# A change to a kernel

A Trainium2 kernel in raw Bass. Each change is traced through the code before it is run; then its result is given, and at the end why.

## The inputs

From the reference program:

~~~python
D_MODEL = 2048
BATCH = 1
SEQ = 512
DEPTH = 1
DEC_BATCH = 8
DEC_SEQ = 8
PAST_LEN = 2048
PAGE_SIZE = 128
ATT_HEADS = 16
ATT_HEAD_DIM = 64
D_ATT = ATT_HEADS * ATT_HEAD_DIM
Q_BLOCK = 128
D_SSM = D_MODEL
SSM_HEAD_DIM = 64
SSM_HEADS = D_SSM // SSM_HEAD_DIM
SSM_GROUPS = 8
SSM_STATE = 128
CONV_WIDTH = 4
CONV_DIM = D_SSM + 2 * SSM_GROUPS * SSM_STATE
SSD_CHUNK = 128
PEER_HEADS = 8
N_KEYS = 128
N_EXPERTS = N_KEYS * N_KEYS
PK_DIM = 256
PK_HALF = PK_DIM // 2
PK_TOPK = 16
PEER_BLOCK = 128
IN_SIZES = (D_ATT, D_ATT, D_ATT, ATT_HEADS, D_SSM, CONV_DIM, SSM_HEADS, D_MODEL, D_MODEL)
N_IN = 3 * D_ATT + ATT_HEADS + D_SSM + CONV_DIM + SSM_HEADS + 2 * D_MODEL
DEEPNORM_ALPHA = (2 * DEPTH) ** 0.25
DEEPNORM_BETA = (8 * DEPTH) ** -0.25
NORM_EPS = 1e-5
CACHE_FORGET_BIAS = 7.0
kernel_name = 'fox_mamba2_peer_hybrid_step'
~~~

The reference program's inputs, by name, type and shape:

~~~text
x_prompt: float32 [1, 512, 2048]
x_sample: float32 [8, 8, 2048]
cache_k: float32 [1, 160, 128, 16, 64]
cache_v: float32 [1, 160, 128, 16, 64]
cache_logf: float32 [1, 160, 128, 16]
state_ssm: float32 [1, 8, 32, 64, 128]
state_conv: float32 [1, 8, 3, 4096]
page_table: int32 [8, 16]
w_in: float32 [1, 2048, 13360]
b_fgate: float32 [1, 16]
conv_w: float32 [1, 4, 4096]
conv_b: float32 [1, 4096]
dt_bias: float32 [1, 32]
a_log: float32 [1, 32]
d_skip: float32 [1, 32]
ssm_norm_w: float32 [1, 2048]
w_br_att: float32 [1, 1024, 2048]
w_br_ssm: float32 [1, 2048, 2048]
w_out: float32 [1, 2048, 2048]
ln1_g: float32 [1, 2048]
ln1_b: float32 [1, 2048]
w_query: float32 [1, 2048, 2048]
sub_keys: float32 [1, 8, 2, 128, 128]
expert_u: float32 [1, 16384, 2048]
expert_v: float32 [1, 16384, 2048]
ln2_g: float32 [1, 2048]
ln2_b: float32 [1, 2048]
~~~

## The kernel

This version passes the check below. Parts that the changes do not touch are left out, as marked.

~~~python
from contextlib import ExitStack
import concourse.bass as bass
from concourse import mybir
F32 = mybir.dt.float32
F32R = mybir.dt.float32r
I32 = mybir.dt.int32
U32 = mybir.dt.uint32
ALU = mybir.AluOpType
ACT = mybir.ActivationFunctionType
AX = mybir.AxisListType.X
ds = bass.ds
P = 128
D = 2048
KT = D // P
TP, NB, TB = 512, 8, 8
TS = NB * TB
T = TP + TS
HALF = T // 2
AH, DH = 16, 64
DA = AH * DH
SH, SG, SR, SN = 32, 8, 4, 128
PAGES, PAGE = 16, 128
PH, NK, TOPK = 8, 128, 16
PICKS = PH * TOPK
# ... lines 25 to 27 left out
LOW = -3.0e38
# ... lines 29 to 31 left out
class Tools:
# ... lines 33 to 35 left out
    def pool_sem(self, name):
        return self.whole.enter_context(self.nc.semaphore(name))
    def sem(self, name):
        self.sems.append(self.ctx.enter_context(self.nc.semaphore(name)))
        return self.sems[-1]
    def run(self, stage, *args):
        self.last_ctx, self.last_sems = self.ctx, self.sems
        self.ctx, self.sems, self.held = ExitStack(), [], {}
        stage(self.nc, self, *args)
        self.last_ctx.close()
# ... lines 46 to 48 left out
    def close(self):
        with self.nc.Block() as block:
            @block.gpsimd
            def _(pool):
# ... lines 53 to 64 left out
        sb = lambda n, s, d=F32: ctx.enter_context(nc.sbuf_tensor(n, s, d))
# ... lines 66 to 76 left out
def project_and_prompt(nc, tl, io, dr, early):
# ... lines 78 to 92 left out
    with ExitStack() as ctx:
        sb = lambda n, s, d=F32: ctx.enter_context(nc.sbuf_tensor(n, s, d))
# ... lines 95 to 101 left out
        acc = ctx.enter_context(nc.psum_tensor("a_acc", [P, 8, 512], F32))
# ... lines 103 to 108 left out
        item_done = tl.sem("a_item_done")
# ... lines 110 to 170 left out
        q_out = tl.sem("d_q_out")
# ... lines 172 to 183 left out
        stage = [flat(out[:, :, :]), flat(vout[:, 0, :, :]), flat(vout[:, 1, :, :]), flat(w[:, 2:4, :])]
# ... lines 185 to 191 left out
        with nc.Block() as block:
            @block.sync
            def _(sp):
# ... lines 195 to 243 left out
            def _(pe):
# ... lines 245 to 276 left out
                def scores(r, s):
                    k, b = s // QB, s % QB
                    n = (b + 1) * P
                    if b == 0:
                        pe.wait_ge(q_out, 4 * r + k + 1)
                    if type(r) is not int or s >= 2:
                        pe.wait_ge(e_out, STEPS * r + s - 1)
                    nc.tensor.matmul(p_s[:, s % 2, 0:n], qa[:, k % 2, b * P:n], ka[:, k % 2, 0:n], start=True, stop=True).then_inc(s_out, 1)
# ... lines 285 to 330 left out
            def _(act):
# ... lines 332 to 454 left out
            def _(dve):
# ... lines 456 to 631 left out
            def _(pool):
# ... lines 633 to 689 left out
def mamba_and_samples(nc, tl, io, dr, early):
    FACN = 5 * 3 * SR
# ... lines 692 to 694 left out
    QS, VS = HQ // 4, DA // 4
    NLOAD = 16 * (1 + 4 + 1)
    CH = [(i * P, P) for i in range(4)] + [(TP, TS)]
    with ExitStack() as ctx:
        sb = lambda n, s, d=F32: ctx.enter_context(nc.sbuf_tensor(n, s, d))
# ... lines 700 to 703 left out
        tf = sb("c_tf", [P, SG, FACN])
# ... lines 705 to 745 left out
        const_in = tl.sem("c_const_in")
# ... lines 747 to 770 left out
        q_in = [tl.sem(f"e_q_in{k}") for k in range(2)]
# ... lines 772 to 774 left out
        q_out = tl.sem("e_q_out")
# ... lines 776 to 793 left out
        with nc.Block() as block:
            @block.sync
            def _(sp):
# ... lines 797 to 854 left out
            def _(pool):
# ... lines 856 to 882 left out
            def _(dve):
# ... lines 884 to 999 left out
                def outputs(b):
# ... lines 1001 to 1003 left out
                    for i in range(2):
                        tv = e_ps[:, 2, i * P:(i + 1) * P].rearrange("p (s c) -> p s c", c=QS)
# ... lines 1006 to 1057 left out
            def _(act):
# ... lines 1059 to 1100 left out
            def _(pe):
# ... lines 1102 to 1166 left out
                def scores(b, u):
                    if u == 0:
                        pe.wait_ge(sn_out, b + 1)
                        pe.wait_ge(rev_out, 1)
                    if u == 2 and b:
                        pe.wait_ge(d_out, b)
                    bank = e_ps[:, u, :]
                    for c in range(4 * u, 4 * u + 4):
                        m = PAGES * b + c
                        pe.wait_ge(k_in[m % RK], 16 * (m // RK) + 16)
                        for i in range(2):
                            for s in range(4):
                                j = 2 * s + i
                                rows = slice(QS * s, QS * s + QS)
                                last = nc.tensor.matmul(bank[rows, (c % 4) * PAGE:(c % 4 + 1) * PAGE],
                                                        qp[:, j * P + QS * s:j * P + QS * s + QS], kr[:, m % RK, j * P:(j + 1) * P],
                                                        start=(i == 0 and c % 4 == 0), stop=False, skip_group_check=True)
                        last.then_inc(k_used, 1)
                    nc.tensor.matmul(bank, sel[:, b, :], rev[:, 512 * u:512 * u + 512], start=False, stop=True,
                                     skip_group_check=True).then_inc(s_out, 1)
# ... lines 1187 to 1222 left out
                for g in range(8):
# ... lines 1224 to 1243 left out
                    values_new(g)
                    square_sums(g)
                    turn_out(g)
                    if g < 7:
                        new_scores(g + 1)
def front(nc, tl, io, dr):
    NTL = D // P
# ... lines 1251 to 1256 stand in the diff
    COLS = ((0, 2 * P), (2 * P, T))
    NX1 = COLS[1][1] - COLS[1][0]
    with ExitStack() as ctx:
        place = lambda c, n, s, d=F32: c.enter_context(nc.sbuf_tensor(n, s, d))
        sb = lambda n, s: place(ctx, n, s)
# ... lines 1262 to 1267 stand in the diff
        xal = place(ctx, "f_xal", [P, KA, T], F32R)
        xah = place(ctx, "f_xah", [P, KA, T], F32R)
        xs, = over(("f_xs", [P, KT, T]))
        x1hA, = over(("f_x1hA", [P, KT, 2 * P], F32R))
        rr, x1T = over(("f_rr", [P, 5, D]), ("f_x1T", [P, KT, T]))
        _, x1l = over(("f_rr_below", [P, 5, D]), ("f_x1l", [P, KT, T], F32R))
# ... lines 1274 to 1286 left out
        acc = ctx.enter_context(nc.psum_tensor("f_acc", [P, 8, 512], F32))
        junk = (x1T[:, :, 2 * P:3 * P], junkB)
# ... lines 1289 to 1293 left out
        const_in = tl.sem("f_const_in")
# ... lines 1295 to 1298 left out
        item_done = tl.sem("f_item_done")
# ... lines 1300 to 1318 left out
        q_out = tl.sem("f_q_out")
# ... lines 1320 to 1325 stand in the diff
        def unit(g, c, i):
# ... lines 1327 to 1332 stand in the diff
            def _(sp):
                def load_item(i):
                    if i >= RW:
                        sp.wait_ge(item_done, i - RW + 1)
                    if i < M2:
                        src = io["w_ba"][2 * i:2 * i + 2].rearrange("a p k c -> p a (k c)")
                        dst = w[:, i % RW, :].rearrange("p (a n) -> p a n", a=2)
                    elif i < O1:
                        src, dst = io["w_bs"][i - M2].rearrange("p k c -> p (k c)"), w[:, i % RW, :]
                    elif i < Q1:
                        g, c, q = out_of(i)
                        src = io["w_out"][:, 4 * q:4 * q + 4, c * 512:c * 512 + 512]
                        dst = w[:, i % RW, :].rearrange("p (k n) -> p k n", n=512)
                    else:
                        src, dst = io["w_query"][(i - Q1) % NTL].rearrange("p k n -> p (k n)"), w[:, i % RW, :]
                    sp.dma_start(dst, src).then_inc(w_in[i % RW], 16)
                def load_gate(s):
                    if s >= 4:
                        sp.wait_ge(mixed, s - 3)
                    sp.dma_start(gate[:, s % 4, :], dr["uT"][(GA0 if s < NTL else GS0) + s % NTL]).then_inc(gate_in[s % 4], 16)
# ... lines 1353 to 1364 left out
                sp.dma_start(ident[:, :], io["ident"]).then_inc(const_in, 16)
                for i in range(RW, ITEMS):
                    load_item(i)
                    if i <= M2:
                        load_gate(2 * i - 2)
# ... lines 1370 to 1375 stand in the diff
                            sp.dma_start(gb[:, b, :], io[name].to_broadcast([P, D])).then_inc(gb_in, 16)
            @block.tensor
            def _(pe):
# ... lines 1379 to 1382 left out
                def merge(step, i, half, ks, hi, lo):
                    if step >= 4:
                        pe.wait_ge(mixed, step - 3)
# ... lines 1386 to 1407 left out
                def out_piece(i):
# ... lines 1409 to 1416 left out
                    for jj, j in enumerate(GROUPS[g]):
                        n = rows_of(j)
                        for kk in range(4):
                            k = 4 * q + kk
                            hi, lo = mixH[:, k, j * P:j * P + n], mixL[:, k, j * P:j * P + n]
# ... lines 1422 to 1425 left out
                    last.then_inc(item_done, 1)
                def query(i):
                    m = i - Q1
                    g = m // NTL
                    lo, hi = COLS[g]
                    if m < 2:
                        pe.wait_ge(summed, (17, 20)[m])
                    if m >= 4:
                        pe.wait_ge(q_out, m - 3)
                    if m == 0:
                        pe.wait_ge(x1_split, 2)
                    if m == NTL:
                        pe.wait_ge(x1_split, 5)
                    for k in range(KT):
                        a, b = wh[:, i % 2, k * P:(k + 1) * P], wl[:, i % RW, k * P:(k + 1) * P]
# ... lines 1441 to 1446 stand in the diff
                        merge(2 * i, i, 0, KA, xah, xal)
                        merge(2 * i + 1, i, 1, KA, xah, xal).then_inc(item_done, 1)
                    elif i < O1:
                        merge(NTL + i - M2, i, 0, KT, xsh, xsl).then_inc(item_done, 1)
                    elif i < Q1:
                        if i == O1:
                            pe.wait_ge(const_in, 16)
                        out_piece(i)
                    else:
# ... lines 1456 to 1461 stand in the diff
                    act.wait_ge(w_in[i % RW], 16 * (i // RW) + 16)
                    if i >= 2:
                        act.wait_ge(item_done, i - 1)
                    for h in range(2):
                        nc.scalar.copy(wh[:, i % 2, h * W // 2:(h + 1) * W // 2], w[:, i % RW, h * W // 2:(h + 1) * W // 2]).then_inc(wh_out, 1)
                def split_xa(q):
                    act.wait_ge(xa_in[q], 16)
                    nc.scalar.copy(xah[:, 2 * q:2 * q + 2, :], xa[:, 2 * q:2 * q + 2, :]).then_inc(xh_out, 1)
                def split_xs(q):
                    act.wait_ge(xs_in[q], 16)
                    nc.scalar.copy(xsh[:, 4 * q:4 * q + 4, :], xs[:, 4 * q:4 * q + 4, :]).then_inc(xh_out, 1)
# ... lines 1473 to 1475 left out
                def mix_hi(n):
                    act.wait_ge(mixed, NTL + n + 1)
                    nc.scalar.copy(mixH[:, n, :], mixT[:, n, :]).then_inc(mixh_out, 1)
# ... lines 1479 to 1494 left out
                def copy_turned(m):
# ... lines 1496 to 1498 left out
                    nc.scalar.copy(x1T[:, 4 * q:4 * q + 4, j * P:j * P + n],
                                   acc[:, 6 + m % 2, :].rearrange("p (a c) -> p a c", c=P)[:, :, 0:n]).then_inc(copied, 1)
                def x1_hi_first(half):
                    act.wait_ge(tok_stored, 32)
                    act.wait_ge(copied, 8)
                    nc.scalar.copy(x1h[0][:, 8 * half:8 * half + 8, :], x1T[:, 8 * half:8 * half + 8, 0:2 * P]).then_inc(x1h_out, 1)
                def x1_hi(j):
                    n = rows_of(j)
                    act.wait_ge(copied, 4 * j + 4)
                    nc.scalar.copy(x1h[1][:, :, (j - 2) * P:(j - 2) * P + n], x1T[:, :, j * P:j * P + n]).then_inc(x1h_out, 1)
                def copy_query(m):
                    lo, hi = COLS[m // NTL]
# ... lines 1511 to 1517 stand in the diff
                    split_xa(q)
                for i in range(ITEMS):
                    if Q1 < i:
                        copy_query(i - Q1 - 1)
# ... lines 1522 to 1545 left out
                    if Q1 <= i < Q1 + 3:
                        square(2 + i - Q1)
                    if i == Q1 + 3:
                        for j in GROUPS[1]:
                            root(j)
                    if Q1 + 4 <= i < Q1 + 7:
# ... lines 1552 to 1557 stand in the diff
                v = nc.vector
                halves = lambda x: x.rearrange("p (h c) -> p h c", h=2)
                def split(i):
                    for h in range(2):
                        dve.wait_ge(wh_out, 2 * i + h + 1)
                        part = slice(h * W // 2, (h + 1) * W // 2)
                        last = v.tensor_tensor(wl[:, i % RW, part], w[:, i % RW, part], wh[:, i % 2, part], ALU.subtract)
                    last.then_inc(w_split, 1)
                def split_xa(q):
                    dve.wait_ge(xh_out, q + 1)
                    k = slice(2 * q, 2 * q + 2)
                    v.tensor_tensor(xal[:, k, :], xa[:, k, :], xah[:, k, :], ALU.subtract).then_inc(xl_out, 1)
                def split_xs(q):
                    dve.wait_ge(xh_out, 4 + q + 1)
                    k = slice(4 * q, 4 * q + 4)
                    v.tensor_tensor(xsl[:, k, :], xs[:, k, :], xsh[:, k, :], ALU.subtract).then_inc(xl_out, 1)
                def mixing(s, i):
                    n = s % NTL
                    src = acc[:, 2 * (s % 4):2 * (s % 4) + 2, 0:HALF]
                    dve.wait_ge(gate_out, s + 1)
                    dve.wait_ge(item_done, i + 1)
# ... lines 1579 to 1588 left out
                def add_residual(g, c, i, item):
# ... lines 1590 to 1596 left out
                    part = rr[0:n, j, c * 512:c * 512 + 512]
# ... lines 1598 to 1623 left out
                def x1_lo_first(half):
# ... lines 1625 to 1627 left out
                    dve.wait_ge(x1h_out, half + 1)
                    v.tensor_tensor(x1l[:, k, 0:2 * P], x1T[:, k, 0:2 * P], x1h[0][:, k, :], ALU.subtract).then_inc(x1_split, 1)
                def x1_lo(j):
                    n = rows_of(j)
                    dve.wait_ge(turned_stored[j], 16)
# ... lines 1633 to 1638 stand in the diff
                    split_xa(q)
                for i in range(ITEMS):
# ... lines 1641 to 1645 left out
                    elif O1 < i <= Q1 and out_of(i - 1)[2] == 3:
                        g, c, _ = out_of(i - 1)
# ... lines 1648 to 1674 left out
                    if i == Q1 + 3:
                        for j in GROUPS[1]:
                            rstd(j)
                    if Q1 + 4 <= i < Q1 + 10:
                        u = i - Q1 - 4
# ... lines 1680 to 1685 stand in the diff
                def store_tile(j):
                    n = rows_of(j)
                    pool.wait_ge(normed, j + 1)
                    pool.dma_start(dr["x1"][j * P:j * P + n, :], rr[0:n, j, :]).then_inc(tok_stored, 16)
# ... lines 1690 to 1694 left out
                def store_query(m):
                    lo, hi = COLS[m // NTL]
                    pool.wait_ge(q_out, m + 1)
                    pool.dma_start(dr["qT"][m % NTL, :, lo:hi], qo[:, m % 4, 0:hi - lo]).then_inc(q_stored[m % 4], 16)
                pool.wait_ge(item_done, O1)
# ... lines 1700 to 1706 left out
                for m in range(NTL):
# ... lines 1708 to 1710 left out
                    if m in (9, 11, 13):
                        store_turned((2, 3, 4)[(9, 11, 13).index(m)])
                for m in range(NTL, 2 * NTL):
                    store_query(m)
                pool.wait_ge(tok_stored, 80)
                for j in range(5):
                    pool.wait_ge(turned_stored[j], 16)
                for k in range(4):
                    pool.wait_ge(q_stored[k], 16 * 8)
def peer(nc, tl, io, dr):
    S = 2 * PH
    R = 8
    UN = 16
    ORDER = (0, 4, 1, 2, 3)
# ... lines 1725 to 1735 left out
    SCORES_AT = {1: 1, 2: 3, 3: 6, 4: 11}
# ... lines 1737 to 1740 left out
    with ExitStack() as ctx:
        sb = lambda n, s, d=F32: ctx.enter_context(nc.sbuf_tensor(n, s, d))
# ... lines 1743 to 1748 stand in the diff
        wb = sb("i_wb", [P, 2, 2, NV])
        gh = sb("i_gh", [P, 2, 2, NV], F32R)
        gl = sb("i_gl", [P, 2, 2, NV], F32R)
        tv, ti, tf, bv, bi, ba, bf, ex, ef = over(
            ("i_tv", [P, S, TOPK], F32), ("i_ti", [P, S, TOPK], U32), ("i_tf", [P, S, TOPK], F32), ("i_bv", [P, PH, TOPK], F32),
            ("i_bi", [P, PH, TOPK], U32), ("i_ba", [P, PH, TOPK], U32), ("i_bf", [P, 2, PH, TOPK], F32), ("i_ex", [P, 2, PICKS], F32),
# ... lines 1755 to 1768 stand in the diff
        vl = sb("i_vl", [P, 2, D], F32R)
        ut = sb("i_ut", [P, RU, KT * P])
# ... lines 1771 to 1777 stand in the diff
        acc = ps[:, 4:8, :].rearrange("p a n -> p (a n)")
        rest = {0: x1[:, 0, :], 4: x1[:, 1, :], 3: x1[:, 0, :], 1: x1[:, 1, :], 2: qt.rearrange("p a b -> p (a b)")}
        sums = {0: acc, 4: acc, 3: sum3[:, :], 1: ps[:, 0:4, :].rearrange("p a n -> p (a n)"), 2: acc}
        const_in = tl.sem("i_const_in")
        gb_in = tl.sem("i_gb_in")
        q_in = tl.sem("i_q_in")
        scored = tl.sem("i_scored")
        s_copied = tl.sem("i_s_copied")
        routed = tl.sem("i_routed")
        best = tl.sem("i_best")
# ... lines 1788 to 1794 stand in the diff
        h_out = tl.sem("i_h_out")
# ... lines 1796 to 1829 left out
        w_flat = dr["Wd"].rearrange("g p r n -> (g p r n)").unsqueeze(1)
        v_rows = io["expert_v"].rearrange("(g p r) d -> g r p d", p=P, r=2)
        adds_by = lambda e: 0 if e < 6 else min(PICKS, (e - 5) * 9 // 8)
        gelu_at = [5] + [4 + 16 * u * 8 // 9 for u in range(1, 8)]
# ... lines 1834 to 1857 stand in the diff
                        sp.wait_ge(gl_out, n - 1)
# ... lines 1859 to 1869 left out
                    sp.dma_start(dr["y"][j * P:j * P + n, :], rest[j][0:n, :]).then_inc(y_out, 16)
# ... lines 1871 to 1877 stand in the diff
                            gate_tiles(0)
# ... lines 1879 to 1882 left out
                for half in range(2):
                    sp.dma_start(x1[half * TS:half * TS + TS, 1, :], dr["x1"][TP:T, :]).then_inc(x1_in[1], 16)
# ... lines 1885 to 1894 left out
                for i, name in enumerate(("ln2_g", "ln2_b")):
                    sp.dma_start(gb[:, i, :], io[name].to_broadcast([P, D])).then_inc(gb_in, 16)
# ... lines 1897 to 1903 left out
                for e in range(4, NE):
# ... lines 1905 to 1909 left out
                    if e == 18:
                        sp.wait_ge(y_out, 16)
                        sp.dma_start(rest[LATE], dr["x1"][LATE * P:LATE * P + P, :]).then_inc(x1_in[0], 16)
                    if e == 22:
                        sp.wait_ge(joined, 1)
                        sp.dma_start(rest[2], dr["x1"][2 * P:3 * P, :]).then_inc(x1_last, 16)
                        store_y(4)
                    if e == 26:
                        sp.wait_ge(y_out, 32)
                        sp.dma_start(rest[1], dr["x1"][P:2 * P, :]).then_inc(x1_in[1], 16)
# ... lines 1920 to 1923 left out
            def _(pe):
# ... lines 1925 to 1936 stand in the diff
                        last.then_inc(scored, 1)
                def dense(lo, hi):
                    for e in range(8 * lo, 8 * hi):
# ... lines 1940 to 1946 left out
                        last.then_inc(e_done, 1)
# ... lines 1948 to 1954 stand in the diff
                    pe.wait_ge(vl_out, e + 1)
                    for i in range(2):
# ... lines 1957 to 1963 left out
                        if e == NE - 1:
# ... lines 1965 to 1971 stand in the diff
                    if p < 5:
                        scores(p)
# ... lines 1974 to 1976 left out
            def _(act):
# ... lines 1978 to 1991 stand in the diff
                    act.wait_ge(e_done, e + 1 + 4)
                    if e >= 4:
                        act.wait_ge(h_stored[m], 16 * (e // 4))
                    nc.scalar.copy(ho[:, m, :], p_h[:, e % 2, 0:ND]).then_inc(h_out, 1)
                    act.wait_ge(h_out, e + 1 + 2)
                    act.dma_start(dr["Ha"][e // 2, :, e % 2, :], ho[:, m, :]).then_inc(h_stored[m], 16)
                def gelus(u):
                    a, b = UN * u, UN * u + UN
                    act.wait_ge(pick_in[u % 2], 256 * (u // 2 + 1))
                    nc.scalar.activation(cf[:, SLOT[LATE], a:b], hs[:, SLOT[LATE], a:b], ACT.Gelu).then_inc(gelu_out, 1)
# ... lines 2002 to 2004 left out
                def gate_hi(n):
# ... lines 2006 to 2008 left out
                    nc.scalar.copy(gh[:, n % 2, :, :], hb[:, n % 2, :, :]).then_inc(gh_out, 1)
                def v_hi(e):
# ... lines 2011 to 2013 left out
                    nc.scalar.copy(vh[:, e % 2, :], ut[:, (e + 2) % RV, :]).then_inc(vh_out, 1)
                def square(j):
                    n, p = rows_of(j), done[j]
                    act.wait_ge(mean_out, p + 1)
                    for q in range(4):
                        act.drain()
                        last = nc.scalar.activation(junk[0:n, :], rest[j][0:n, 512 * q:512 * q + 512], ACT.Square,
                                                    bias=st[0:n, j, 1:2], accum_out=st[0:n, j, 2 + q:3 + q])
                    last.then_inc(squares, 1)
                def root(j):
# ... lines 2024 to 2030 stand in the diff
                            gate(p)
                        if p and SCORES_AT[p] == r:
                            copy_scores(p)
                    if r == 7:
                        act.wait_ge(u_dots, 1)
                        nc.scalar.activation(cf[:, SLOT[0], :], hs[:, SLOT[0], :], ACT.Gelu).then_inc(gelu_out, 1)
                    if r == 12:
                        act.wait_ge(u_dots, 2)
                        nc.scalar.activation(cf[:, SLOT[4], 0:HP], hs[:, SLOT[4], 0:HP], ACT.Gelu).then_inc(gelu_out, 1)
# ... lines 2040 to 2077 left out
            def _(dve):
# ... lines 2079 to 2096 left out
                def one_half(n, half):
                    four = [n, PH, TOPK, TOPK]
                    eq = s1[0:n, :, :].rearrange("p (h k) (a b) -> p h (k a) b", k=2, b=TOPK)
# ... lines 2100 to 2109 left out
                    tfh = tf[0:n, :, :].rearrange("p (h k) a -> p h k a", k=2)[:, :, half, :]
                    v.tensor_tensor(eq, eq, tfh.unsqueeze(2).to_broadcast(four), ALU.mult)
                    dve.drain()
                    v.tensor_reduce(ex[0:n, half, :], eq.rearrange("p h k a -> p (h k) a"), AX, ALU.add)
                    dve.drain()
                def route(p, part):
                    j, n = ORDER[p], rows_of(ORDER[p])
# ... lines 2117 to 2126 stand in the diff
                        cand = s1[0:n, :, :].rearrange("p (h k) (a b) -> p h (k a) b", k=2, b=TOPK)
                        v.tensor_tensor(cand, halves[:, :, 0, :].unsqueeze(3).to_broadcast(four),
                                        halves[:, :, 1, :].unsqueeze(2).to_broadcast(four), ALU.add)
                        dve.drain()
                    wide = lambda i: s1[0:n, 2 * i:2 * i + 2, :].rearrange("p a b -> p (a b)")
                    if part == 2:
                        top16(n, wide, 0, 4, bv, bi)
                    if part == 3:
# ... lines 2135 to 2142 stand in the diff
                        v.scalar_tensor_tensor(ef[0:n, :], ex[0:n, 0, :], float(NK), ex[0:n, 1, :], ALU.mult, ALU.add)
                        dve.drain()
                        v.tensor_copy(ei[0:n, j, :], ef[0:n, :])
                        if j in DENSE:
                            v.tensor_copy(ed[:, DENSE.index(j), :], ef[:, :])
                        if p >= 2:
                            v.tensor_scalar(hx[0:n, j, :], ef[0:n, :], float(ND if j == LATE else NV), tcol[0:n, j - 1:j], ALU.mult, ALU.add)
                        dve.drain().then_inc(routed, 1)
                    if part == 6:
                        dve.wait_ge(gate_e, p + 1)
                        v.tensor_reduce(sm[0:n, 0, :], gv, AX, ALU.add)
                        dve.drain()
                        v.reciprocal(sm[0:n, 1, :], sm[0:n, 0, :])
                        dve.drain()
                        v.tensor_tensor(gv, gv, sm[0:n, 1, :].unsqueeze(2).to_broadcast([n, PH, TOPK]), ALU.mult)
                        dve.drain().then_inc(gates_out, 1)
                def residual(j, count):
                    dve.wait_ge(x1_in[place[j]], count)
# ... lines 2161 to 2245 left out
                def hooks(c):
                    for first, i in SUMS_AT.items():
                        if first <= c < first + PH:
                            sum_gates(i, c - first)
                    for first, p in ROUTE_AT.items():
                        if first <= c < first + 6:
# ... lines 2252 to 2259 stand in the diff
                        dot(0, 8 * c + k, 8 * c + k)
# ... lines 2261 to 2321 left out
            def _(pool):
# ... lines 2323 to 2329 left out
                def scatter(s):
                    i, k = s // PICKS, s % PICKS
                    if k % TOPK == 0:
                        pool.wait_ge(gates_summed, s // TOPK + 1)
# ... lines 2334 to 2337 left out
                def scatters_by(m):
                    return 0 if m < 144 else PICKS * (m - 143) // 88 if m < 232 else min(2 * PICKS, PICKS + m - 231)
                def scatters(m):
# ... lines 2341 to 2347 stand in the diff
                pool.dma_start(ei[TS:P, 4, 0:HP], ei[0:TS, 4, HP:PICKS]).then_inc(moved, 16)
                pool.dma_start(gt[TS:P, 4, 0:HP], gt[0:TS, 4, HP:PICKS]).then_inc(moved, 16)
# ... lines 2350 to 2353 left out
                for k in range(PICKS):
                    gather(first_v[0] + k, io["expert_v"], ei[:, 0, k:k + 1])
                    scatters(first_v[0] + k)
# ... lines 2357 to 2363 stand in the diff
                    pick(k)
                for k in range(R):
                    gather(first_v[LATE] + k, io["expert_v"], ei[:, LATE, k:k + 1])
                for k in range(PICKS):
# ... lines 2368 to 2376 left out
def build(nc, io, dr):
    dr = dict(dr)
# ... lines 2379 to 2381 left out
    tl = Tools(nc, whole)
    with ExitStack() as both:
        early = Early(nc, tl, both)
        for stage in (project_and_prompt, mamba_and_samples):
            tl.run(stage, io, dr, early)
    for stage in (front, peer):
        tl.run(stage, io, dr)
    tl.close()
    whole.close()
def kernel(**inputs):
    import numpy as np
    import concourse.bacc as bacc
    from concourse import mybir as mb
    from concourse.bass_utils import run_bass_kernel_spmd as run
# ... lines 2396 to 2407 left out
    pairs = lambda w: w.reshape(SG, 2, P).transpose(0, 2, 1)
# ... lines 2409 to 2454 left out
    io = {n: nc.dram_tensor("in_" + n, w.shape, mb.dt.from_np(w.dtype), kind="ExternalInput").ap() for n, w in arrays.items()}
    dr = {n: nc.dram_tensor("out_" + n, s, F32, kind="ExternalOutput").ap() for n, s in OUTS.items()}
# ... lines 2457 to 2471 left out
~~~

## The check

Each version is built for the chip and then run in the instruction-level simulator with its race detector on. The run must end, and the outputs must be finite and agree with the reference within bounds. A version can fail by a data race, a semaphore race, a deadlock, NaN or inf, wrong values, a read of memory that it has not written, or a refusal by the build. The simulator fills memory that was never written with NaN and refuses most reads of bytes that still belong to an earlier tile.

## Change 1, to the kernel above

~~~diff
--- before.py
+++ after.py
@@ -1251,6 +1251,7 @@
     KA = DA // P
     W = KT * P
     RW = 3
+    S = 2 * PH
     M1, M2, O1, Q1 = 0, NTL // 2, NTL // 2 + NTL, NTL // 2 + 3 * NTL
     ITEMS = Q1 + 2 * NTL
     GROUPS = ((0, 1), (2, 3, 4))
@@ -1262,6 +1263,11 @@
         def over(*named):
             with ExitStack() as c:
                 return [place(c, *one) for one in named]
+        (_, qt, sk, s1, tv, ti, tf, bv, bi, ba, bf, ex, ef, _, ei, gt, iota) = over(
+            ("f_skip", [P, 1280]), ("f_qt", [P, S, P]), ("f_sk", [P, S, NK]), ("f_s1", [P, S, NK]),
+            ("f_tv", [P, S, TOPK]), ("f_ti", [P, S, TOPK], U32), ("f_tf", [P, S, TOPK]), ("f_bv", [P, PH, TOPK]),
+            ("f_bi", [P, PH, TOPK], U32), ("f_ba", [P, PH, TOPK], U32), ("f_bf", [P, 2, PH, TOPK]), ("f_ex", [P, 2, PICKS]),
+            ("f_ef", [P, PICKS]), ("f_skip2", [P, 256]), ("f_ei", [P, 5, PICKS], I32), ("f_gt", [P, 5, PICKS]), ("f_iota", [P, TOPK]))
         xa, = over(("f_xa", [P, KA, T]))
         qo, = over(("f_qo", [P, 4, NX1]))
         mixH, = over(("f_mixH", [P, KT, T], F32R))
@@ -1320,6 +1326,10 @@
         q_stored = [tl.pool_sem(f"f_q_stored{k}") for k in range(4)]
         tok_stored = tl.pool_sem("f_tok_stored")
         turned_stored = [tl.pool_sem(f"f_turned_stored{j}") for j in range(5)]
+        keys_in = tl.sem("f_keys_in")
+        iota_in = tl.sem("f_iota_in")
+        scored = tl.sem("f_scored")
+        s_copied = tl.sem("f_s_copied")
         rows_of = lambda j: TT[j][1]
         def out_bank(g, c, i):
             return 2 * (c % 2) + i if g == 0 else ((4, 5, 0), (1, 2, 3))[c % 2][i]
@@ -1327,6 +1337,8 @@
             return (0 if g == 0 else 8) + c * len(GROUPS[g]) + i
         out_of = lambda i: ((i - O1) // 16, (i - O1) // 4 % 4, (i - O1) % 4)
         TURN_AT = {i: [i - (O1 + 20)] for i in range(O1 + 20, O1 + 28)}
+        SCORES_AT = (Q1 + NTL - 2, Q1 + NTL + 1)
+        ROUTE_FROM = Q1 + NTL + 1
         TURN_AT.update({Q1 + 7 + u: [8 + 2 * u, 9 + 2 * u] for u in range(6)})
         with nc.Block() as block:
             @block.sync
@@ -1370,6 +1382,12 @@
                         load_gate(2 * i - 1)
                     elif i <= O1:
                         load_gate(NTL + i - 1 - M2)
+                    if i == Q1 + 4:
+                        sp.wait_ge(item_done, Q1)
+                        sp.dma_start(sk[:, :, :], io["keysT"]).then_inc(keys_in, 16)
+                    if i == Q1 + NTL + 4:
+                        sp.wait_ge(item_done, Q1 + NTL)
+                        sp.dma_start(iota[:, :], io["iota16"]).then_inc(iota_in, 16)
                     if i == O1 + 3:
                         sp.wait_ge(mixed, 2 * NTL)
                         for b, name in enumerate(("ln1_g", "ln1_b")):
@@ -1441,6 +1459,16 @@
                         xh, xl = x1h[g][:, k, :], x1l[:, k, lo:hi]
                         last = three(acc[:, m % 4, 0:hi - lo], ((a, xh), (a, xl), (b, xh)), k, 0, KT - 1)
                     last.then_inc(item_done, 1)
+                def scores(half):
+                    pe.wait_ge(q_out, 8 * half + 8)
+                    if half == 0:
+                        pe.wait_ge(keys_in, 16)
+                    else:
+                        pe.wait_ge(s_copied, 1)
+                    for h in range(8):
+                        last = nc.tensor.matmul(acc[:, 4 + h // 4, (h % 4) * NK:(h % 4 + 1) * NK], qt[:, 8 * half + h, :],
+                                                sk[:, 8 * half + h, :], start=True, stop=True)
+                    last.then_inc(scored, 1)
                 for i in range(ITEMS):
                     pe.wait_ge(w_split, i + 1)
                     if i < M2:
@@ -1456,6 +1484,8 @@
                         query(i)
                     for m in TURN_AT.get(i, ()):
                         turn(m)
+                    if i in SCORES_AT:
+                        scores(SCORES_AT.index(i))
             @block.scalar
             def _(act):
                 def split(i):
@@ -1511,7 +1541,14 @@
                     act.wait_ge(item_done, Q1 + m + 1)
                     if m >= 4:
                         act.wait_ge(q_stored[m % 4], 16 * (m // 4))
-                    nc.scalar.copy(qo[:, m % 4, 0:hi - lo], acc[:, m % 4, 0:hi - lo]).then_inc(q_out, 1)
+                    if m < NTL:
+                        nc.scalar.copy(qt[:, m, :], acc[:, m % 4, 0:P])
+                    nc.scalar.copy(qo[:, m % 4, 0:hi - lo], acc[:, m % 4, 0:hi - lo])
+                    act.drain().then_inc(q_out, 1)
+                def copy_scores(half):
+                    act.wait_ge(scored, half + 1)
+                    nc.scalar.copy(s1[:, 8 * half:8 * half + 8, :].rearrange("p a b -> p (a b)"),
+                                   acc[:, 4:6, :].rearrange("p a n -> p (a n)")).then_inc(s_copied, 1)
                 split_xa(0)
                 split(0)
                 for q in range(1, 4):
@@ -1552,6 +1589,8 @@
                         scale(2 + i - Q1 - 4)
                     if i in (Q1 + 9, Q1 + 11, Q1 + 13):
                         x1_hi(2 + (i - Q1 - 9) // 2)
+                    if i - 1 in SCORES_AT:
+                        copy_scores(SCORES_AT.index(i - 1))
                 copy_query(2 * NTL - 1)
             @block.vector
             def _(dve):
@@ -1633,6 +1672,66 @@
                     dve.wait_ge(x1h_out, j + 1)
                     v.tensor_tensor(x1l[:, :, j * P:j * P + n], x1T[:, :, j * P:j * P + n], x1h[1][:, :, (j - 2) * P:(j - 2) * P + n],
                                     ALU.subtract).then_inc(x1_split, 1)
+                def top(step, src, lo, hi, vals, idx):
+                    for i in range(lo, hi):
+                        if step == 0:
+                            v.max(vals[:, i, 0:8], src(i))
+                        if step == 1:
+                            v.max_index(idx[:, i, 0:8], vals[:, i, 0:8], src(i))
+                        if step == 2:
+                            v.match_replace(src(i), vals[:, i, 0:8], src(i), LOW)
+                        if step == 3:
+                            v.max(vals[:, i, 8:16], src(i))
+                        if step == 4:
+                            v.max_index(idx[:, i, 8:16], vals[:, i, 8:16], src(i))
+                    dve.drain()
+                def numbers(half, step):
+                    four = [P, PH, TOPK, TOPK]
+                    eq = s1[:, :, :].rearrange("p (h k) (a b) -> p h (k a) b", k=2, b=TOPK)
+                    if step == 0:
+                        v.tensor_scalar(ba[:, :, :], bi[:, :, :], (4, 15)[half], None, (ALU.logical_shift_right, ALU.bitwise_and)[half])
+                        dve.drain()
+                        v.tensor_copy(bf[:, half, :, :], ba[:, :, :])
+                        dve.drain()
+                        v.tensor_tensor(eq, iota[:, :].unsqueeze(1).unsqueeze(1).to_broadcast(four),
+                                        bf[:, half, :, :].unsqueeze(3).to_broadcast(four), ALU.is_equal)
+                    if step == 1:
+                        tfh = tf[:, :, :].rearrange("p (h k) a -> p h k a", k=2)[:, :, half, :]
+                        v.tensor_tensor(eq, eq, tfh.unsqueeze(2).to_broadcast(four), ALU.mult)
+                        dve.drain()
+                        v.tensor_reduce(ex[:, half, :], eq.rearrange("p h k a -> p (h k) a"), AX, ALU.add)
+                    dve.drain()
+                def route_first(piece):
+                    four = [P, PH, TOPK, TOPK]
+                    head = lambda i: s1[:, i, :]
+                    wide = lambda i: s1[:, 2 * i:2 * i + 2, :].rearrange("p a b -> p (a b)")
+                    if piece < 6:
+                        half, part = piece // 3, piece % 3
+                        if part == 0:
+                            dve.wait_ge(s_copied, half + 1)
+                        for step in ((0, 1), (2, 3), (4,))[part]:
+                            top(step, head, 8 * half, 8 * half + 8, tv, ti)
+                    if piece == 5:
+                        v.tensor_copy(tf[:, :, :], ti[:, :, :])
+                        pairs = tv[:, :, :].rearrange("p (h k) a -> p h k a", k=2)
+                        v.tensor_tensor(s1[:, :, :].rearrange("p (h k) (a b) -> p h (k a) b", k=2, b=TOPK),
+                                        pairs[:, :, 0, :].unsqueeze(3).to_broadcast(four),
+                                        pairs[:, :, 1, :].unsqueeze(2).to_broadcast(four), ALU.add)
+                        dve.drain()
+                    for step, lo in (((0, 0), (1, 0), (2, 0)), ((3, 0), (4, 0), (0, 4)), ((1, 4), (2, 4), (3, 4)), ((4, 4),)
+                                     )[piece - 6] if 6 <= piece < 10 else ():
+                        top(step, wide, lo, lo + 4, bv, bi)
+                    if piece == 9:
+                        dve.wait_ge(item_done, Q1 + NTL)
+                        dve.wait_ge(iota_in, 16)
+                        v.tensor_tensor(gt[:, 0, :].rearrange("p (h k) -> p h k", h=PH), bv[:, :, :],
+                                        bv[:, :, 0:1].to_broadcast([P, PH, TOPK]), ALU.subtract)
+                    if 9 <= piece < 13:
+                        numbers((piece - 9) // 2, (piece - 9) % 2)
+                    if piece == 13:
+                        v.scalar_tensor_tensor(ef[:, :], ex[:, 0, :], float(NK), ex[:, 1, :], ALU.mult, ALU.add)
+                        dve.drain()
+                        v.tensor_copy(ei[:, 0, :], ef[:, :])
                 split_xa(0)
                 split(0)
                 for q in range(1, 4):
@@ -1680,6 +1779,8 @@
                         (weight, bias)[u % 2](2 + u // 2)
                     if i in (Q1 + 11, Q1 + 13, Q1 + 15):
                         x1_lo(2 + (i - Q1 - 11) // 2)
+                    if 0 <= i - ROUTE_FROM < 14:
+                        route_first(i - ROUTE_FROM)
             @block.gpsimd
             def _(pool):
                 tl.clear_last(pool)
@@ -1743,6 +1844,9 @@
         def over(*named):
             with ExitStack() as c:
                 return [c.enter_context(nc.sbuf_tensor(n, sh, d)) for n, sh, d in named]
+        hs = sb("i_hs", [P, 3, PICKS])
+        cf = sb("i_cf", [P, 3, PICKS])
+        junk = sb("i_junk", [P, 512])
         qt = sb("i_qt", [P, S, P])
         sk, s1 = over(("i_sk", [P, S, NK], F32), ("i_s1", [P, S, NK], F32))
         hb = sb("i_hb", [P, 2, 2, NV])
@@ -1755,14 +1859,12 @@
             ("i_ef", [P, PICKS], F32))
         sum3 = sb("i_sum3", [P, D])
         ei = sb("i_ei", [P, 5, PICKS], I32)
+        gt = sb("i_gt", [P, 5, PICKS])
+        iota = sb("i_iota", [P, TOPK])
         hx = sb("i_hx", [P, 5, PICKS], I32)
-        gt = sb("i_gt", [P, 5, PICKS])
         ed = sb("i_ed", [P, 2, PICKS])
         gd = sb("i_gd", [P, 2, PICKS])
-        hs = sb("i_hs", [P, 3, PICKS])
-        cf = sb("i_cf", [P, 3, PICKS])
         sm = sb("i_sm", [P, 2, PH])
-        iota = sb("i_iota", [P, TOPK])
         tcol = sb("i_tcol", [P, 3])
         xT, ho = over(("i_xT", [P, KT, ND], F32), ("i_ho", [P, 4, ND], F32))
         vh = sb("i_vh", [P, 2, D], F32R)
@@ -1771,7 +1873,6 @@
         gb = ut[:, RU - 2:RU, :]
         row = sb("i_row", [P, R, D])
         x1 = sb("i_x1", [P, 2, D])
-        junk = sb("i_junk", [P, 512])
         st = sb("i_st", [P, 5, 10])
         ps = ctx.enter_context(nc.psum_tensor("i_ps", [P, 8, 512], F32))
         p_s, p_h = ps[:, 0:2, :], ps[:, 2:4, :]
@@ -1788,7 +1889,6 @@
         gate_e = tl.sem("i_gate_e")
         gates_out = tl.sem("i_gates_out")
         x1_in = [tl.sem(f"i_x1_in{k}") for k in range(2)]
-        q_first = [tl.sem(f"i_q_first{k}") for k in range(2)]
         xT_in = [tl.sem(f"i_xT_in{k}") for k in range(4)]
         ut_in = [tl.sem(f"i_ut_in{k}") for k in range(RU)]
         e_done = tl.sem("i_e_done")
@@ -1834,24 +1934,20 @@
         with nc.Block() as block:
             @block.sync
             def _(sp):
-                for half in range(2):
-                    ks = slice(8 * half, 8 * half + 8)
-                    sp.dma_start(qt[:, ks, :], dr["qT"][ks, :, 0:P].rearrange("k p n -> p k n")).then_inc(q_first[half], 16)
-                    sp.dma_start(sk[:, ks, :], io["keysT"][:, ks, :]).then_inc(q_first[half], 16)
+                sp.dma_start(x1[:, 0, :], dr["x1"][0:P, :]).then_inc(x1_in[0], 16)
                 for e in range(2):
                     sp.dma_start(ut[:, e, :], io["u_tiles"][e].rearrange("p k n -> p (k n)")).then_inc(ut_in[e], 16)
                     if e == 0:
                         for q in range(4):
                             ks = slice(4 * q, 4 * q + 4)
                             sp.dma_start(xT[:, ks, :], dr["x1T"][ks, :, P:4 * P].rearrange("k p n -> p k n")).then_inc(xT_in[q], 16)
-                sp.dma_start(iota[:, :], io["iota16"]).then_inc(const_in, 16)
                 sp.dma_start(tcol[:, :], io["tcol"]).then_inc(const_in, 16)
-                sp.dma_start(x1[:, 0, :], dr["x1"][0:P, :]).then_inc(x1_in[0], 16)
                 for e in range(2, RU):
                     sp.dma_start(ut[:, e, :], io["u_tiles"][e].rearrange("p k n -> p (k n)")).then_inc(ut_in[e], 16)
                 def keys(p):
                     j, n = ORDER[p], rows_of(ORDER[p])
-                    sp.wait_ge(scored, 2 * p)
+                    if p > 1:
+                        sp.wait_ge(scored, 2 * p - 2)
                     sp.dma_start(qt[:, :, 0:n], dr["qT"][:, :, j * P:j * P + n].rearrange("k p n -> p k n")).then_inc(q_in, 16)
                 def gate_tiles(n):
                     if n >= 2:
@@ -1871,7 +1967,7 @@
                 def tiles(lo, hi):
                     for e in range(max(8 * lo, RU), 8 * hi):
                         if e == NE - 6:
-                            sp.wait_ge(routed, 5)
+                            sp.wait_ge(routed, 4)
                             sp.wait_ge(placed, 16 * 2 * PICKS)
                             for m in range(4):
                                 sp.wait_ge(h_stored[m], 16)
@@ -1925,12 +2021,10 @@
                 pe.sem_inc(e_done, 4)
                 def scores(p):
                     n = rows_of(ORDER[p])
-                    if p:
-                        pe.wait_ge(q_in, 16 * p)
+                    pe.wait_ge(q_in, 16 * p)
                     for half in range(2):
-                        if p == 0:
-                            pe.wait_ge(q_first[half], 32)
-                        pe.wait_ge(s_copied, 2 * p + half)
+                        if p > 1 or half:
+                            pe.wait_ge(s_copied, 2 * p - 2 + half)
                         for i in range(8):
                             last = nc.tensor.matmul(p_s[0:n, i // 4, (i % 4) * NK:(i % 4 + 1) * NK], qt[:, 8 * half + i, 0:n],
                                                     sk[:, 8 * half + i, :], start=True, stop=True)
@@ -1948,7 +2042,7 @@
                 def dense_v(e):
                     n, r = e // 2, e % 2
                     if e == 0:
-                        pe.wait_ge(s_copied, 10)
+                        pe.wait_ge(s_copied, 8)
                         pe.wait_ge(h_out, NE + 2)
                     if r == 0:
                         pe.wait_ge(gl_out, n + 1)
@@ -1965,7 +2059,6 @@
                             last.then_inc(tile_done, 1)
                     if e < NE - 1:
                         last.then_inc(v_done, 1)
-                scores(0)
                 edges = [0] + [SCORES_AT[p] for p in range(1, 5)] + [16]
                 for p in range(1, 6):
                     dense(edges[p - 1], edges[p])
@@ -1978,14 +2071,16 @@
                 act.sem_inc(h_out, 2)
                 def copy_scores(p):
                     n = rows_of(ORDER[p])
-                    act.wait_ge(routed, p)
+                    if p > 1:
+                        act.wait_ge(routed, p - 1)
                     for half in range(2):
-                        act.wait_ge(scored, 2 * p + half + 1)
+                        act.wait_ge(scored, 2 * p - 2 + half + 1)
                         nc.scalar.copy(s1[0:n, 8 * half:8 * half + 8, :].rearrange("p a b -> p (a b)"),
                                        p_s[0:n, :, :].rearrange("p a n -> p (a n)")).then_inc(s_copied, 1)
                 def gate(p):
                     j, n = ORDER[p], rows_of(ORDER[p])
-                    act.wait_ge(best, p + 1)
+                    if p:
+                        act.wait_ge(best, p)
                     nc.scalar.activation(gt[0:n, j, :], gt[0:n, j, :], ACT.Exp).then_inc(gate_e, 1)
                 def evict(e):
                     m = e % 4
@@ -2024,7 +2119,6 @@
                     n, p = rows_of(j), done[j]
                     act.wait_ge(var_out, p + 1)
                     nc.scalar.activation(st[0:n, j, 8:9], st[0:n, j, 7:8], ACT.Sqrt).then_inc(root_out, 1)
-                copy_scores(0)
                 for r in range(16):
                     for p in range(5):
                         if GATE_AT[p] == r:
@@ -2117,10 +2211,10 @@
                     four = [n, PH, TOPK, TOPK]
                     gv = gt[0:n, j, :].rearrange("p (h k) -> p h k", h=PH)
                     if part == 0:
-                        dve.wait_ge(s_copied, 2 * p + 1)
+                        dve.wait_ge(s_copied, 2 * p - 1)
                         top16(n, lambda i: s1[0:n, i, :], 0, 8, tv, ti)
                     if part == 1:
-                        dve.wait_ge(s_copied, 2 * p + 2)
+                        dve.wait_ge(s_copied, 2 * p)
                         top16(n, lambda i: s1[0:n, i, :], 8, 16, tv, ti)
                         v.tensor_copy(tf[0:n, :, :], ti[0:n, :, :])
                         halves = tv[0:n, :, :].rearrange("p (h k) a -> p h k a", k=2)
@@ -2135,8 +2229,8 @@
                         top16(n, wide, 4, 8, bv, bi)
                         v.tensor_tensor(gv, bv[0:n, :, :], bv[0:n, :, 0:1].to_broadcast([n, PH, TOPK]), ALU.subtract).then_inc(best, 1)
                     if part == 4:
-                        if p == 0:
-                            dve.wait_ge(const_in, 32)
+                        if p == 1:
+                            dve.wait_ge(const_in, 16)
                         one_half(n, 0)
                     if part == 5:
                         one_half(n, 1)
@@ -2252,8 +2346,6 @@
                             route(p, c - first)
                     if c in GATES_AT:
                         route(GATES_AT[c], 6)
-                for part in range(6):
-                    route(0, part)
                 residual(0, 16)
                 for c in range(16):
                     for k in range(8):
@@ -2341,7 +2433,6 @@
                     for s in range(scatters_by(m - 1), scatters_by(m)):
                         scatter(s)
                 tl.clear_last(pool)
-                pool.wait_ge(routed, 1)
                 for k in range(PICKS):
                     gather(k, io["expert_u"], ei[:, 0, k:k + 1])
                 pool.wait_ge(gates_out, 2)
@@ -2357,7 +2448,7 @@
                 for k in range(HP):
                     gather(first_v[4] + k, io["expert_v"], ei[:, 4, k:k + 1])
                     scatters(first_v[4] + k)
-                pool.wait_ge(routed, 5)
+                pool.wait_ge(routed, 4)
                 for m in range(4):
                     pool.wait_ge(h_stored[m], 16 * (NE // 4))
                 for k in range(UN):
~~~

### Trace

1. Inventory, in diff order.
- `front`: adds `S`; adds an `over(...)` of 17 names at the stage base; adds sems `keys_in`, `iota_in`, `scored`, `s_copied`; adds `SCORES_AT = (Q1+14, Q1+17)` and `ROUTE_FROM = Q1+17`.
- SP: loads `sk` at `Q1+4` and `iota` at `Q1+20`.
- PE: `scores(half)` into `acc` banks 4 and 5.
- ACT: `copy_query` also writes `qt`, and a drain increments `q_out`; `copy_scores` is new.
- DVE: `route_first` in 14 pieces.
- `peer`: `hs`, `cf`, `junk` go first, and `gt`, `iota` follow `ei`; tile 0's loads, scores and routing go; counts on `scored`, `s_copied`, `routed`, `best`, `const_in` shift; `q_first` goes.

2. Do the two layouts agree? Offsets in 4-byte words from the stage base. Peer: `hs` 384 + `cf` 384 + `junk` 512 = 1280, equal to `f_skip`. Then `qt` 1280..3328, `sk` 3328..5376, `s1` 5376..7424. After that `over` frees, and `hb`, `wb`, `gh`, `gl` take 4*NV each from 3328. `DENSE` has two tiles, which suggests NV = 256 and an end at 7424, where `f_tv` starts. The NV line is left out, but `ed` is `[P, 2, PICKS]`, consistent with it. The front small buffers take 256*3+128*3+256*2+128 = 1792, and `f_skip2` 256 makes 2048, equal to `sum3`. `ei` is 9472..10112, `gt` 10112..10752, `iota` 10752..10768 in both. Both stages make this their first placement.

3. Which front data lies there? `qo` is 4*320 = 1280, ending exactly at `f_qt`. `mixH` is 0..9216; persistent `xal` and `xah` also fill 0..9216. `rr` and `x1hA` start at 9216; `x1hA` ends at 13312. So `ef` ends at 9216, while `ei`, `gt`, `iota` lie inside `x1hA` and `rr` tile 0.

4. Is `sk` loaded over a live `mixH`? The last reader is out item Q1-1. `sp.wait_ge(item_done, Q1)` orders the load behind it. `qt[:, 0, :]` is written after `item_done >= Q1+1`. `s1` and `tv` follow through `scored` and `s_copied`.

5. Are `iota` and `gt` written over a live `x1hA`? Its PE readers are the group 0 queries, items Q1..Q1+15. Both writers wait for `item_done` Q1+16 (`Q1 + NTL`). The DVE reader `x1_lo_first` feeds `x1_split`, which query 0 awaits. The store of `rr` tile 0 precedes `x1hA` by `act.wait_ge(tok_stored, 32)`. `ei` comes at piece 13, later on DVE.

6. Could the unprinted placement of `x1h[1]` share 9472..10768? `x1_hi(2)` writes it at Q1+9 while group 0 queries still read `x1h[0]` until Q1+15, so in passing code it is disjoint from 9216..13312. Later tensors are placed above persistent `xah`, so they do not enter 0..9216 either.

7. PSUM. Queries use banks m%4, turns use 6 and 7. Banks 4 and 5 last held group 1 output sums; query 1 waits `summed >= 20`, all 8+12 units. `scores(0)` follows at item Q1+14. `scores(1)` waits `s_copied >= 1`, so ACT's read of both banks is over. Eight 128-column outputs fill two banks, each `start=True, stop=True`, without accumulation across them.

8. `q_out`. For m = 0, two ACT copies read `acc[:, 0]`, and then `act.drain().then_inc(q_out, 1)`. The Trainium skill's PSUM page says that a drain waits for the engine to go idle, so one count covers `qt` and `qo`. m = 15 gives 16, which `scores(1)` awaits. m = 31 skips `qt`. Group 0 columns 0:P are tokens 0..127, the slice that peer used to load.

9. Can the waits lock? PE at Q1+14 wants `q_out` 8, which ACT posts at i = Q1+8 with `item_done` Q1+8 and `q_stored[3]` 16 needed. `keys_in` needs SP at Q1+4, whose slot wait is `item_done` Q1+2. ACT at Q1+15 waits `scored` 1, which PE posts after item Q1+14. PE at Q1+17 wants `q_out` 16 (ACT at Q1+16) and `s_copied` 1 (ACT at Q1+15). ACT at Q1+18 wants `scored` 2. DVE wants `s_copied` 1 at Q1+17: PE must only have finished item Q1+14 and its scores, whose weights were split earlier. At Q1+20 it wants 2, needing PE through Q1+17. At Q1+26 it wants `iota_in`, issued at SP's Q1+20. No cycle appears.

10. DVE arithmetic. Pieces 0..2 give steps 0,1 / 2,3 / 4 on heads 0..7, 3..5 on 8..15; each `top` ends in a drain. ACT's second `s1` half is disjoint from the first. Piece 5 builds the candidates. Pieces 6..9 run five steps for lo = 0, then for lo = 4: (0,1,2), (3,4 | 0), (1,2,3), (4); all ten. Only then does `numbers(0, 0)` overwrite `s1`. In that call `ba` is drained before `bf`, and `bf` before `eq`. Pieces 10, 11, 12 are (0,1), (1,0), (1,1). Piece 13 is i = Q1+30, and the loop ends at Q1+31, so it runs. All inputs start at partition 0 in SBUF, so the vector page's hang rule on different quadrants has no case.

11. Peer counts. Tile p = 1 is now first. `scored` after tile p-1 is 2p-2: `keys(2)` waits 2. `scores(1)` half 0 needs nothing, half 1 waits `s_copied` 1; p = 4 half 1 waits 7. Total 8, as `dense_v` asks. `copy_scores(2)` waits `routed` 1, the end of tile 1's routing. Route parts wait 2p-1 and 2p. Four `routed` posts meet both `>= 4` waits. `gate(1)` waits `best` 1; `gate(0)` needs none, as `gt` comes from front. `gates_out` still gets p = 0 through `route(GATES_AT[c], 6)`. `const_in` now gets 16 from `tcol`, awaited at p = 1. `q_in` is 16p. Unprinted waits on these names cannot be read.

12. Removed waits: Pool's `routed >= 1` guarded `ei[:, 0]`. The writer is now `v.tensor_copy(ei[:, 0, :], ef[:, :])` in the previous Block. It has no drain after it, but peer starts behind the Block end, on which inter-stage DRAM hand-overs such as `dr["x1"]` also depend.

13. Does reading `i_ei`, `i_gt`, `i_iota`, `i_sk` after writes under `f_` names count as stale? No write occurs under the peer names before the first read. The bytes are written, so no NaN fill is there. The check's refusal concerns bytes still owned by an earlier tile. `over` closes every scope before any instruction uses the tensor, and x1T/x1l share 19456..28672 with in-place use, so scope-based ownership would already misfit these buffers. This remains the one doubtful access.

14. Weighing. Orders, counts and addresses close on printed lines. The riskiest new access is the gather through `ei[:, 0, k:k+1]` at peer's start; it is covered by front's `tensor_copy` at the same offset 9472 and the Block boundary. The expected result is a pass, with a stale-tile refusal as the residual risk.

Verdict before the run: it passes the check (chance of passing: 80 in 100).

### Result

The version read memory that it had not written, or went out of bounds.

~~~text
RuntimeError: Attempt to read data for sbuf tensor i_ei (id: 141) accessed memory that's potentially conflicting with
  - f_ei (line 1261, 
~~~

## Trying a fix

Step 13 found it: `i_ei` (id 141) is read while its bytes still belong to `f_ei`, placed at line 1261; the message is cut there. `i_sk`, `i_gt` and `i_iota` share the slip. `peer` must read through `front`'s tensors, its own placements only reserving the room.

~~~diff
--- before.py
+++ after.py
@@ -1269,4 +1269,5 @@
             ("f_bi", [P, PH, TOPK], U32), ("f_ba", [P, PH, TOPK], U32), ("f_bf", [P, 2, PH, TOPK]), ("f_ex", [P, 2, PICKS]),
             ("f_ef", [P, PICKS]), ("f_skip2", [P, 256]), ("f_ei", [P, 5, PICKS], I32), ("f_gt", [P, 5, PICKS]), ("f_iota", [P, TOPK]))
+        tl.kept = sk, ei, gt, iota
         xa, = over(("f_xa", [P, KA, T]))
         qo, = over(("f_qo", [P, 4, NX1]))
@@ -1849,5 +1850,5 @@
         junk = sb("i_junk", [P, 512])
         qt = sb("i_qt", [P, S, P])
-        sk, s1 = over(("i_sk", [P, S, NK], F32), ("i_s1", [P, S, NK], F32))
+        _, s1 = over(("i_sk", [P, S, NK], F32), ("i_s1", [P, S, NK], F32))
         hb = sb("i_hb", [P, 2, 2, NV])
         wb = sb("i_wb", [P, 2, 2, NV])
@@ -1859,7 +1860,8 @@
             ("i_ef", [P, PICKS], F32))
         sum3 = sb("i_sum3", [P, D])
-        ei = sb("i_ei", [P, 5, PICKS], I32)
-        gt = sb("i_gt", [P, 5, PICKS])
-        iota = sb("i_iota", [P, TOPK])
+        sb("i_ei", [P, 5, PICKS], I32)
+        sb("i_gt", [P, 5, PICKS])
+        sb("i_iota", [P, TOPK])
+        sk, ei, gt, iota = tl.kept
         hx = sb("i_hx", [P, 5, PICKS], I32)
         ed = sb("i_ed", [P, 2, PICKS])
~~~

The four handed-over buffers are now written and read under one name each, so no read meets another tensor's bytes. Space and addresses stay as they were. The handles outlive their scope, as every tensor from `over` already does. What remains is the hand-over at the Block end, where piece 13's copy has no drain of its own, and any fault in `peer`'s shifted counts that the early stop hid. Neither looks likely. Chance of passing: 82 in 100.

The patched version passed the check.

The run confirms that reading through the writing tensors satisfies the ownership check and that the shifted counts pass; the patched version was not run on a chip. The patch only quiets the check: the program moves the same data in the same order and, if NV is 256 as step 2 infers from a left-out line, at the same addresses. It gives up nothing of the change. The handles for `sk`, `gt` and `iota` were not tested alone, and no run reported those buffers.

## Why change 1 failed

The rule comes from the check's own text: most reads of bytes that still belong to an earlier tile are refused. Before the change `peer` filled these buffers under its own names, by the loads of `sk` and `iota` and by tile 0's `route`.

A chip reads addresses, not names. By the printed offsets (the NV line apart) both tensors start at word 9472, so only the checker objects. No version was run on a chip.

The trace in hindsight. Step 13 went wrong. It wrote down the decisive fact, "No write occurs under the peer names before the first read", and the rule about bytes that still belong to an earlier tile, and left them as a doubt.

It weighed ownership as a matter of allocation scopes and took `x1T` and `x1l`, which share 19456..28672, as evidence that aliasing is tolerated. That pair shows nothing of the sort. `x1_lo_first` and `x1_lo` write `x1l` before PE reads it as `x1l`, and they read `x1T` as `x1T`; each read uses the name last written.

Step 12 stopped at the ordering of `ei` across the Block and did not ask under which tensor it was read. Step 14 named the gather through `ei[:, 0, k:k+1]` as the riskiest access, and then called it covered by a write at the same offset. It also said that the addresses close on printed lines, though the NV line is left out. Step 2's matching offsets show why the data would be right, which is a different question from ownership. They hold if NV is 256, and the room that `peer` reserves in the patched version rests on them.

To carry over. When a change hands SBUF data on, from one stage to the next or within a stage, by placing a new tensor over the same bytes, check that the reader uses the tensor that wrote the bytes; under this simulator equal addresses are not enough.
